# A change to a kernel

A Trainium2 kernel in Tile. Each change is traced through the code before it is run; then its result is given, and at the end why.

## The inputs

From the reference program:

~~~python
D_MODEL = 1024
BATCH = 1
SEQ = 2048
DEPTH = 1
HEAD_DIM = 64
N_HEADS_FOX = D_MODEL // (2 * HEAD_DIM)
N_HEADS_SB = D_MODEL // (2 * HEAD_DIM)
D_FOX = N_HEADS_FOX * HEAD_DIM
D_SB = N_HEADS_SB * HEAD_DIM
D_MIX = D_FOX + D_SB
N_IN = 3 * D_FOX + 3 * D_SB + N_HEADS_FOX
BLOCK_Q = 128
D_FF = int(round(8 * D_MODEL / 3 / 64)) * 64
CONV_WIDTH = 3
N_MOD = 6
EPS = 1e-6
kernel_name = 'hybrid_fox_stickbreaking_convffn_adaln'
_drawn_inputs = setup_inputs
def setup_inputs(seed: int = 0) -> dict:
    key = jax.random.key(seed)
    ks = jax.random.split(key, 16)
    L, D = DEPTH, D_MODEL
    f32 = jnp.float32
    def nrm(k, shape, s):
        return jax.random.normal(k, shape, f32) * s
    return {
        'x': nrm(ks[0], (BATCH, SEQ, D), 1.0),
        'c': nrm(ks[1], (BATCH, D), 1.0),
        'w_ada': nrm(ks[2], (L, D, N_MOD * D), D ** -0.5),
        'b_ada': nrm(ks[3], (L, N_MOD * D), 0.02),
        'g_attn': 1.0 + nrm(ks[4], (L, D), 0.02),
        'w_in': nrm(ks[5], (L, D, N_IN), D ** -0.5),
        'b_fgate': 2.0 + nrm(ks[6], (L, N_HEADS_FOX), 0.5),
        'g_out_fox': 1.0 + nrm(ks[7], (L, D_FOX), 0.02),
        'g_out_sb': 1.0 + nrm(ks[8], (L, D_SB), 0.02),
        'w_out': nrm(ks[9], (L, D_MIX, D), D_MIX ** -0.5),
        'g_mlp': 1.0 + nrm(ks[10], (L, D), 0.02),
        'w_up': nrm(ks[11], (L, D, 2 * D_FF), D ** -0.5),
        'conv_w': nrm(ks[12], (L, CONV_WIDTH, 2 * D_FF), CONV_WIDTH ** -0.5),
        'conv_b': nrm(ks[13], (L, 2 * D_FF), 0.02),
        'w_down': nrm(ks[14], (L, D_FF, D), D_FF ** -0.5),
        'g_final': 1.0 + nrm(ks[15], (D,), 0.02),
    }
def setup_inputs(seed=0):
    import zlib
    import numpy as np
    out = dict(_drawn_inputs(seed))
    spreads = {}
    factors = {'g_attn': 4.805,
     'g_out_fox': 7.924,
     'g_out_sb': 7.462,
     'g_mlp': 4.529,
     'conv_b': 5.551,
     'g_final': 2.85}
    for name, (base, spread) in spreads.items():
        noise = np.random.default_rng([zlib.crc32(name.encode()), seed]).standard_normal(out[name].shape)
        drawn = base * np.exp(spread * noise) if base else spread * noise
        out[name] = __import__('jax').numpy.asarray(drawn.astype(out[name].dtype))
    for name, factor in factors.items():
        out[name] = (out[name] * factor).astype(out[name].dtype)
    return out
~~~

## The kernel

This version passes the check below. Parts that the changes do not touch are left out, as marked.

~~~python
from contextlib import ExitStack, contextmanager, nullcontext
import concourse.bass as bass
import concourse.tile as tile
from concourse import mybir
from concourse._compat import with_exitstack
from concourse.masks import make_identity
F32 = mybir.dt.float32
F32R = mybir.dt.float32r
BF16 = mybir.dt.bfloat16
AF = mybir.ActivationFunctionType
ALU = mybir.AluOpType
PSUM = bass.MemoryType.PSUM
DRAM = bass.MemoryType.DRAM
P = 128
S = 2048
D = 1024
KT = D // P
HD = 64
NH = 8
NPAIR = 8
TB = 512
NTB = S // TB
DFF = 2752
NFULL = DFF // P
REST = DFF - NFULL * P
EPS = 1e-6
BIG = 1e30
@with_exitstack
def kernel_body(ctx: ExitStack, tc: tile.TileContext, x, c, w_ada, b_ada, g_attn, w_in, b_fgate,
# ... lines 30 to 33 left out
    def f(t):
        return t.bitcast(F32)
    def split(hi, lo, src, lo_engine=None):
        nc.scalar.activation(hi, src, AF.Copy)
        (lo_engine or nc.gpsimd).tensor_sub(lo, src, f(hi))
    const = ctx.enter_context(tc.tile_pool(name="const", bufs=1))
    dram = ctx.enter_context(tc.tile_pool(name="dram", bufs=1, space=DRAM))
    hs = [[dram.tile([P, 2, TB], F32, name=f"hs{t}_{k}") for k in range(KT)] for t in range(NTB)]
    os_ = [[dram.tile([P, TB], F32, name=f"os{p}_{t}") for t in range(NTB)] for p in range(NPAIR)]
    hms = [dram.tile([P, KT, 2 * TB], F32, name=f"hm{s}") for s in range(2)]
    gs = [[dram.tile([P if k < NFULL else REST, 2 * TB], F32, name=f"g{k}_{s}") for s in range(2)]
          for k in range(NFULL + 1)]
    wos = [dram.tile([P, 2, D], F32, name=f"wos{k}") for k in range(KT)]
    x1s = [dram.tile([P, D], F32, name=f"x1s{t}") for t in range(S // P)]
# ... lines 48 to 54 left out
    rstd = [dram.tile([2 * NPAIR, TB], F32, name=f"rstd{t}") for t in range(NTB)]
# ... lines 56 to 76 left out
    def rms_scale(pool, xts, tag, junk=None):
# ... lines 78 to 87 left out
        for _ in g:
            pass
    def interleave(main, n, fillers, follow):
        live = [[g, k, 0] for g, k, _ in fillers if g is not None]
        for i, _ in enumerate(main):
            tick()
            follow(i)
            for e in live:
                while e[2] < (i + 1) * e[1] / n:
                    e[2] += 1
                    if next(e[0], StopIteration) is StopIteration:
                        e[2] = 1 << 30
        for g, _, whole in fillers:
            if g is not None and whole:
                drain(g)
    pools = {}
    def open_pool(name, side=None, space=None):
        st = pools[name] = ExitStack()
        kw = dict(space=space) if space is not None else {}
        return st.enter_context(tc.tile_pool(name=name, bufs=1, side=side, reuse_waits="tile", **kw))
# ... lines 108 to 112 left out
    sl_ = open_pool("sl")
# ... lines 114 to 116 left out
    def bank(pool, tag, bufs):
        return pool.tile([P, 512], F32, name=f"ps_{tag}", tag=tag, bufs=bufs)
    pj = lambda: bank(psa, "pj", 2)
    qk = lambda: bank(psb, "qk", 2)
    pt = lambda: bank(psb, "pt", 3)
    pv = lambda: bank(psb, "pv", 1)
    def load_x(tb):
        xts = [px.tile([P, D], F32, name="xt", tag="xt", bufs=4) for _ in range(TB // P)]
        for i, xt in enumerate(xts):
            nc.sync.dma_start(xt, x[tb * TB + i * P:tb * TB + (i + 1) * P, :])
        return xts
# ... lines 128 to 131 left out
    def begin_block(tb):
        blocks.append(load_x(tb))
    def normalize_block(xts):
        junk = f(sb.tile([P, 2, 2 * 2 * P], F32R, name="at", tag="at", bufs=3)).rearrange("p a n -> p (a n)")
        r = rms_scale(px, xts, "a", junk)
        for i, xt in enumerate(xts):
# ... lines 138 to 140 left out
    def load_ada(g):
        for m in range(4):
# ... lines 143 to 149 left out
            elif m < 2:
                w = sb.tile(shape, F32, name="ada", tag="at", bufs=3)
# ... lines 152 to 157 left out
            adas.append(w)
    def load_raw(first, step):
        ws = []
        for m in range(2):
            w = sb.tile([P, 4, 2, P], F32, name="raws", tag="V", bufs=5)
            for k in range(4):
                r = (4 * m + k) * P
                nc.sync.dma_start(w[:, k], w_in[r:r + P, first:first + (step + 1) * P].rearrange(
                    "p (a n) -> p a n", n=P)[:, 0:step + 1:step, :])
# ... lines 167 to 169 left out
    @contextmanager
    def fixed():
        with ExitStack() as order:
            for ins in last.values():
                order.enter_context(tc.issue_after(ins))
            n = len(nc.cur_bb.bb.instructions)
            yield
        for ins in nc.cur_bb.bb.instructions[n:]:
            last[ins.engine] = ins
# ... lines 179 to 181 left out
    with fixed():
# ... lines 183 to 192 left out
    raws = {"qk": next(raw_qk)}
    load_ada(1)
    next(raw_qk)
# ... lines 196 to 198 left out
    raws["v"] = next(raw_v)
    next(raw_v)
# ... lines 201 to 206 left out
    def unpack_rows():
# ... lines 208 to 210 left out
        nc.vector.scalar_tensor_tensor(gba, cols[:, R_BA + KT:R_BA + 2 * KT], 1.0, cols[:, R_GA:R_GA + KT], ALU.add, ALU.mult)
# ... lines 212 to 215 left out
    class mod_cols:
# ... lines 217 to 221 left out
        def add(self, k0, k1):
# ... lines 223 to 225 left out
            for k in range(max(1, k0), k1):
                nc.vector.scalar_tensor_tensor(self.t, self.w[k], cs[:, k:k + 1], self.t, ALU.mult, ALU.add)
        def total(self, *ks):
            for k in ks:
                a, v = (self.t, ones[:, 0:1]) if k is None else (self.w[k], cs[:, k:k + 1])
                b = self.b[:, 4 * len(self.terms):][:, 0:4]
                self.terms.append(k)
                for i in range(4):
                    nc.tensor.matmul(b[:, i:i + 1], a[:, i // 2, i % 2 * P:(i % 2 + 1) * P], v, start=True, stop=True)
        def finish(self):
            g, n = self.g, len(self.terms)
            k2 = slice(2 * g, 2 * g + 2)
            m = sm.tile([P, 4], F32, name="msum", bufs=2)
            nc.vector.tensor_reduce(m, self.b[:, 0:4 * n].rearrange("p (j i) -> p i j", i=4),
                                    mybir.AxisListType.X, ALU.add)
            nc.vector.tensor_add(mod_a[:, 1, k2], m[:, 0:2], cols[:, R_BA + 2 * g:R_BA + 2 * g + 2])
            nc.vector.tensor_mul(m[:, 2:4], m[:, 2:4], cols[:, R_GA + 2 * g:R_GA + 2 * g + 2])
            nc.vector.tensor_add(mod_a[:, 0, k2], m[:, 2:4], gba[:, k2])
    def forget_sums():
# ... lines 245 to 255 left out
        for t in range(NTB):
# ... lines 257 to 259 left out
            nc.vector.tensor_tensor_scan(z, e, e, carry, ALU.add, ALU.bypass)
# ... lines 261 to 263 left out
    def load_w(kind, p):
        base = (0 if kind == "fox" else 3 * 512) + p * P
        def load(tag, kt, first, step):
            if (kind, p) == ("sb", 0):
                raw = raws[tag][kt]
            else:
                raw = sl_.tile([P, 2, P], F32, name=f"raw_{tag}", tag="wraw", bufs=3)
                nc.sync.dma_start(raw, w_in[kt * P:(kt + 1) * P, first:first + (step + 1) * P].rearrange(
                    "p (a n) -> p a n", n=P)[:, 0:step + 1:step, :])
# ... lines 273 to 275 left out
            lo = nc.vector if (kind, p) == ("sb", 0) else None
            split(w[:, 0], w[:, 1], raw, lo)
            if tag == "v" and (kind, p) == ("sb", 0):
                split(w_[:, 0, 2 * P:], w_[:, 1, 2 * P:], wfr[:, kt], lo)
            return w if tag == "qk" else w_
        def load_qk(kt):
            qk_.append(load("qk", kt, base, 4))
        def load_v():
            return [load("v", kt, base + 1024, 1) for kt in range(KT)] if p % 2 == 0 else None
# ... lines 285 to 300 left out
    def load_unit(kind, p, tb, res):
# ... lines 302 to 305 left out
        for h in range(2):
            rows = slice(h * HD, (h + 1) * HD)
            for r in range(2):
                half = slice(r * HD, (r + 1) * HD)
# ... lines 310 to 312 left out
        res.append((Q, K, V))
    def finish_proj(kind, p, tb, aq, w, hts, ak=None):
# ... lines 315 to 318 left out
        nc.scalar.activation(q2[:, 0], aq, AF.Copy, scale=-HD ** -0.5)
        nc.vector.scalar_tensor_tensor(q2[:, 1], aq, -HD ** -0.5, f(q2[:, 0]), ALU.mult, ALU.subtract)
        if direct:
            for h in range(2):
                for r in range(2):
                    nc.sync.dma_start(f(Q[r * HD:(r + 1) * HD, h]), f(q2[h * HD:(h + 1) * HD]))
        else:
            q_ = qs[kind, p, tb] = dram.tile([P, 2, 2, TB], F32, name=f"qk_{kind}{p}_{tb}", bufs=1)
            nc.sync.dma_start(q_[:, 0], f(q2))
        if ak is None:
# ... lines 329 to 333 left out
        k2 = staged()
        split(k2[:, 0], k2[:, 1], ak, nc.vector)
        if direct:
            for h in range(2):
                for r in range(2):
                    nc.sync.dma_start(f(K[r * HD:(r + 1) * HD, h]), f(k2[h * HD:(h + 1) * HD, r]))
        else:
            nc.sync.dma_start(qs[kind, p, tb][:, 1], f(k2))
        yield
        if p % 2 == 0:
# ... lines 344 to 347 left out
            step, width = (1, 2 * P + NH) if forget else (2, 2 * P)
# ... lines 349 to 352 left out
            for i in range(0, 4, step):
                av = pj()
                for t in range(step):
                    tok = slice((i + t) * P, (i + t + 1) * P)
# ... lines 357 to 365 left out
                av = av[:, 0:step * 2 * P].rearrange("p (t e h d) -> p t e h d", t=step, e=2, h=2)
                if kind == "sb":
                    nc.vector.tensor_copy(vr[:, i:i + step], av.rearrange("p t e h d -> p t (e h d)"))
                else:
                    if i == 0:
                        Vs = value_tiles()
                    for e, v in enumerate(Vs):
                        v = v[:, i:i + step]
                        split(v[:, :, :, 0:HD], v[:, :, :, HD:P], av[:, :, e], nc.vector)
# ... lines 375 to 386 left out
        if direct:
            results[kind, p].append((Q, K, V))
# ... lines 389 to 392 left out
    def steps_of_values(g, tb, vr, Vs):
# ... lines 394 to 399 left out
        before = value_tile(2 * g)
# ... lines 401 to 403 left out
        for e, v in enumerate(Vs):
            split(v[:, :, :, 0:HD], v[:, :, :, HD:P], dv[:, :, e])
    def proj(kind, p, tb, w):
        hts = []
        aq = pj()
        for kt in range(KT):
            h = h_tile()
            nc.sync.dma_start(f(h), hs[tb][kt])
            hts.append(h)
# ... lines 413 to 415 left out
        yield from finish_proj(kind, p, tb, aq, w, hts)
    def keep_warm(n):
        for _ in range(n):
            nc.tensor.matmul(warm[:, 0:2 * P], ones, edge[:, 0:2 * P], start=True, stop=True)
    def first_block(w):
        xts = blocks[0]
        with fixed():
            keep_warm(WARM[0])
        for i, xt in enumerate(xts):
            with fixed():
                normalize_block([xt])
        with fixed():
            unpack_rows()
            keep_warm(WARM[1])
        stage = [sb.tile([P, 2, TB], F32, name="xT", tag="K", bufs=5) for _ in range(KT // 2)]
        for kt in range(KT):
            b = pt()
            with fixed():
                for i, xt in enumerate(xts):
                    nc.tensor.transpose(b[:, i * P:(i + 1) * P], xt[:, kt * P:(kt + 1) * P], ident)
                nc.scalar.activation(stage[kt // 2][:, kt % 2], b, AF.Copy)
        aq, ak = pj(), qk()
        hts = []
        def stage_h(kt):
            hf = px.tile([P, TB], F32, name="hf_a", bufs=2)
            nc.scalar.activation(hf, stage[kt // 2][:, kt % 2], AF.Identity, scale=mod_a[:, 0, kt:kt + 1],
                                 bias=mod_a[:, 1, kt:kt + 1])
            h = h_tile()
            split(h[:, 0], h[:, 1], hf, nc.vector)
            nc.sync.dma_start(hs[0][kt], f(h))
            hts.append(h)
# ... lines 447 to 449 left out
        def do(fn, *args):
            with fixed():
# ... lines 452 to 457 left out
        do(ms[0].add, 0, DIRECT)
# ... lines 459 to 461 left out
        for g in range(KT // 2):
            m = ms[g + 1]
            if m:
                do(m.add, 0, 3)
# ... lines 466 to 470 left out
            if m:
                do(m.add, 3, DIRECT)
# ... lines 473 to 478 left out
        with fixed():
            w[1:] = [w[2]()]
        with fixed():
            normalize_block(blocks[1])
        g = finish_proj("sb", 0, 0, aq, w, hts, ak)
        for _ in range(SPLIT):
            next(g)
# ... lines 486 to 488 left out
    def stage_block(tb):
        xts = blocks[tb]
        stages[tb] = []
        for kt in range(KT):
# ... lines 493 to 495 left out
            for i, xt in enumerate(xts):
                nc.tensor.transpose(b[:, i * P:(i + 1) * P], xt[:, kt * P:(kt + 1) * P], ident)
            scale, bias = mod_a[:, 0, kt:kt + 1], mod_a[:, 1, kt:kt + 1]
            if kt % 2:
                nc.vector.tensor_scalar(t[:, 1], b, scale, bias, ALU.mult, ALU.add)
            else:
                nc.scalar.activation(t[:, 0], b, AF.Identity, scale=scale, bias=bias)
            stages[tb].append(t[:, kt % 2])
            yield
    def norm_proj(tb, w):
        if tb > 1:
            yield from stage_block(tb)
        else:
            for _ in range(KT):
# ... lines 510 to 514 left out
        for kt in range(KT):
            h = h_tile()
            split(h[:, 0], h[:, 1], stages[tb][kt], nc.vector if kt % 2 else None)
            nc.sync.dma_start(hs[tb][kt], f(h))
            hts.append(h)
# ... lines 520 to 523 left out
        yield from finish_proj("sb", 0, tb, aq, w, hts)
    def logits(cw, qcols, hl, Q, K):
        b = qk()
        nc.tensor.matmul(b[:, :cw], Q[:, hl, 0, qcols], K[:, hl, :cw], start=True, stop=False)
        marks.append(nc.tensor.matmul(b[:, :cw], Q[:, hl, 1, qcols], K[:, hl, :cw], start=False, stop=True).ins)
        return b
    def weighted(o, kts, blk, V, hl, first, last, diag):
        b = pt()
        at = sb.tile([P, 2, 2 * 2 * P], F32R, name="at", tag="at", bufs=3)
        order = [(1, 0), (0, 0), (0, 1), (1, 1)]
        for i, (kk, qi) in enumerate(order):
            if not (diag and i == 0):
                nc.tensor.transpose(b[:, i * P:(i + 1) * P], blk(kts[kk], qi), ident)
# ... lines 537 to 550 stand in the diff
        for ch in range(n - 1, -1, -1):
            at = []
            for qi in range(2):
                need = min(512, (2 * j + qi + 1) * P - ch * 512)
                b = logits(max(need, 2 * P), slice((qc + qi) * P, (qc + qi + 1) * P), hl, Q, K[ch])
                r = sx.tile([P, 512], F32, name="r", bufs=7)
                a = sx.tile([P, 512], F32, name="a", bufs=7)
                nc.scalar.activation(r[:, :need], b[:, :need], AF.Sigmoid)
                nc.scalar.activation(a[:, :need], b[:, :need], AF.Sigmoid, scale=-1.0)
                if right[qi] is None:
                    nc.gpsimd.affine_select(out=a[:, need - P:need], in_=a[:, need - P:need], pattern=[[-1, P]],
                                            base=-1, channel_multiplier=1, compare_op=ALU.is_ge, fill=0.0)
                rev = a[:, 0:need][:, ::-1]
                nc.vector.tensor_tensor_scan(rev, r[:, 0:need][:, ::-1], rev,
                                             0.0 if right[qi] is None else right[qi][:, 0:1], ALU.mult, ALU.add)
                right[qi] = a
                at.append(a)
            yield
            nk = min(4, 2 * j + 2 - 4 * ch)
            for m in range(0, nk, 2):
                kts = [4 * ch + m, 4 * ch + m + 1]
                weighted(o, kts, lambda kt, qi: at[qi][:, (kt - 4 * ch) * P:(kt - 4 * ch + 1) * P], V, hl,
                         ch == n - 1 and m == 0, ch == 0 and m == nk - 2, kts[0] == 2 * j)
                yield
    def load_sums(p):
        sums = [[], []]
        for t in range(0, NTB, 2):
            for h in range(2):
                b = px.tile([P, D], F32, name="Fb", tag="xt", bufs=4)
                nc.sync.dma_start(b, fs[2 * p + h:2 * p + h + 1, t * TB:(t + 2) * TB].to_broadcast([P, D]))
                sums[h] += [b[:, 0:TB], b[:, TB:D]]
        return sums
    def fox_head(j, qc, hl, Q, K, V, o, Fb, ls):
        n = (2 * j + 2 + 3) // 4
        rows_ = []
        for qi in range(2):
            W = (2 * j + qi + 1) * P
            a = sx.tile([P, S], F32, name="p", bufs=4)
            mn = None
            for ch in range(n):
                need = min(512, W - ch * 512)
                b = logits(max(need, 2 * P), slice((qc + qi) * P, (qc + qi + 1) * P), hl, Q, K[ch])
                sl = slice(ch * 512, ch * 512 + need)
                m2 = sx.tile([P, 1], F32, name="mn", bufs=8)
# ... lines 595 to 602 stand in the diff
                mn = m2
            nc.scalar.activation(a[:, 0:W], a[:, 0:W], AF.Exp, scale=-1.0, bias=mn, accum_out=ls[:, hl, qc + qi:qc + qi + 1])
            rows_.append(a)
            yield
        for m in range(0, 2 * j + 2, 2):
# ... lines 608 to 614 stand in the diff
        for d in deferred:
            d[1] -= n
        while deferred and deferred[0][1] <= 0:
            deferred.pop(0)[0]()
    def attend(kind, p, tb, res, Fbs):
        Q = res[tb][0]
        K = [r[1] for r in res]
        V = [r[2] for r in res]
        oT = sb.tile([P, TB], F32, name="oT", bufs=2)
        last_unit = (kind, p, tb) == units[-1]
        if kind == "fox":
            ls = sx.tile([P, 2, 4], F32, name="ls", bufs=2)
        mp = p if kind == "fox" else p + 4
        def head_var(j2):
            sq = (sx.tile([P, 2 * P], F32, name="sq", bufs=1) if kind == "sb" else
                  px.tile([P, TB], F32, name="sq", tag="z", bufs=2)[:, 0:2 * P])
            cols_ = slice(j2 * 2 * P, (j2 + 1) * 2 * P)
            nc.gpsimd.tensor_mul(sq, oT[:, cols_], oT[:, cols_])
            def reduce():
                b = bank(psd, "t", 2) if last_unit and j2 else pt()
                for t in range(2):
                    nc.tensor.matmul(b[:, 2 * t:2 * t + 2], sq[:, t * P:(t + 1) * P], headsel, start=True, stop=True)
                v = var[tb][:, 2 * j2:2 * j2 + 2, 2 * mp:2 * mp + 2]
                bv = b[:, 0:4].rearrange("p (t h) -> p t h", t=2)
                if kind == "fox":
                    l = ls[:, :, 2 * j2:2 * j2 + 2]
                    nc.vector.scalar_tensor_tensor(l, l, EPS, l, ALU.mult, ALU.mult)
                    nc.vector.scalar_tensor_tensor(v, bv, 1.0 / HD, l.rearrange("p h t -> p t h"), ALU.mult, ALU.add)
                else:
                    nc.vector.tensor_scalar(v, bv, 1.0 / HD, EPS, ALU.mult, ALU.add)
            deferred.append([reduce, 13])
        for j2 in range(2):
            j = 2 * tb + j2
            for hl in range(2):
                o = pv()
                if kind == "sb":
                    yield from sb_head(j, 2 * j2, hl, Q, K, V, o)
# ... lines 652 to 658 stand in the diff
        yield
    def fold_out(gt):
        for kt in range(KT):
            raw = wide()
            nc.sync.dma_start(raw, w_out[kt * P:(kt + 1) * P, :])
            for n in range(2):
                sl = slice(n * TB, (n + 1) * TB)
                nc.vector.scalar_tensor_tensor(raw[:, sl], raw[:, sl], cols[:, R_GF + kt:R_GF + kt + 1], gt[:, sl],
                                               ALU.mult, ALU.mult)
                w = h_tile()
                split(w[:, 0], w[:, 1], raw[:, n * TB:(n + 1) * TB])
                nc.sync.dma_start(wos[kt][:, :, n * TB:(n + 1) * TB], f(w))
                yield
    def late_mod():
        cr = f(h_tile())[0:2 * NFULL + 1].rearrange("p a (b n) -> p (a b) n", b=4)[:, 0:4]
        for k in range(4):
            src = conv_w[k] if k < 3 else conv_b[0]
            for i in range(2):
                base = i * DFF
                nc.sync.dma_start(cr[i * NFULL:(i + 1) * NFULL, k],
                                  src[base:base + NFULL * P].rearrange("(t p) -> t p", p=P))
                nc.sync.dma_start(cr[2 * NFULL:2 * NFULL + 1, k, i * REST:(i + 1) * REST],
                                  src[base + NFULL * P:base + DFF].rearrange("(t p) -> t p", t=1))
# ... lines 682 to 687 left out
        for part, gate in late:
            wsum = wide()
            for kt in range(KT):
                w = wide()
                nc.sync.dma_start(w, w_ada[kt * P:(kt + 1) * P, part * D:(part + 1) * D])
                for n in range(0, D, 512):
                    sl = slice(n, n + 512)
                    if kt == 0:
                        nc.gpsimd.tensor_scalar_mul(wsum[:, sl], w[:, sl], cs[:, 0:1])
                    else:
                        nc.scalar.activation(w[:, sl], w[:, sl], AF.Copy, scale=cs[:, kt:kt + 1])
                        nc.gpsimd.tensor_add(wsum[:, sl], wsum[:, sl], w[:, sl])
                yield
            if gate is not None:
                gt = wide()
                nc.sync.dma_start(gt, b_ada[0:1, part * D:(part + 1) * D].to_broadcast([P, D]))
# ... lines 704 to 708 left out
                if gate == 0:
                    yield from fold_out(gt)
# ... lines 711 to 719 left out
        nc.vector.scalar_tensor_tensor(mod_m[:, 0], mod_m[:, 0], 1.0, cols[:, R_GM:R_GM + KT], ALU.add, ALU.mult)
        yield
    units = [(k, p, tb) for k in ("sb", "fox") for p in range(4) for tb in range(NTB)]
    weights = {}
    results = {}
    def proj_gen(u):
        kind, p, tb = u
        if tb == 0:
            weights[kind, p] = load_w(kind, p)
            results[kind, p] = []
# ... lines 730 to 733 left out
        kind, p, tb = u
# ... lines 735 to 738 left out
        kind, p, tb = u
# ... lines 740 to 742 left out
    projected = [0, 1]
    def project():
        for u in units[1:]:
            for _ in proj_gen(u):
                projected[0] += 1
                yield
            projected[1] += 1
    ahead = project()
# ... lines 751 to 754 left out
    def pace(i):
        n = attend_steps(units[i])
        due = sum(proj_steps(u) for u in units[:i + 2])
        total = sum(proj_steps(u) for u in units)
        done = sum(weight(u) for u in units[START:i])
        span = sum(weight(u) for u in units[START:STOP])
        base = sum(proj_steps(u) for u in units[:START + 1])
        first = projected[0]
        for m in range(1, n + 1):
            yield max(first + (due - first) * min(1.0, m / (0.8 * n)),
                      base + (total - base) * (done + weight(units[i]) * m / n) / span if i >= START else 0)
    LAG, ENDQ = 12, 16
    LATE, PER = 12, 3
    START, STOP = 3, 30
    HT = 2 * P
    NU = S // HT
    mixes = {u: [] for u in range(NU)}
    wo = [[] for _ in range(NPAIR)]
    def head_root(tb):
        v = var[tb].rearrange("p t h -> p (t h)")
        nc.scalar.activation(v, v, AF.Sqrt)
        nc.vector.reciprocal(v, v)
# ... lines 777 to 803 stand in the diff
        return [t[:, 0], t[:, 1]]
    def out_matmuls(u, b, t, n, pp):
        for p in (2 * pp, 2 * pp + 1):
            for i, (a, bb) in enumerate(((0, 0), (0, 1), (1, 0))):
                nc.tensor.matmul(b, mixes[u][p][:, a, t * P:(t + 1) * P], wo[p][n][:, bb],
                                 start=p == 0 and i == 0, stop=p == NPAIR - 1 and i == 2)
    def add_out(b, xt, n):
        nc.vector.tensor_add(xt[:, n * 512:(n + 1) * 512], b, xt[:, n * 512:(n + 1) * 512])
    def load_res(u, t, xt):
        row = u * HT + t * P
        nc.sync.dma_start(xt, x[row:row + P, :])
    def big4(name):
        return big.tile([P, 2, TB], F32R, name=name, tag="big", bufs=20)
    def halves(t):
        return [t[:, i].rearrange("p (w n) -> p w n", w=2) for i in range(2)]
# ... lines 819 to 860 stand in the diff
            return pool.tile([P, 2, HT], F32, name="hf_m", tag="hf", bufs=3)
        return px.tile([P, TB], F32, name="hf_m", tag="hf_a", bufs=2).rearrange("p (k n) -> p k n", k=2)
    class finish_out:
        def __init__(self, u, xts, pool):
            self.u, self.xts, self.pool = u, xts, pool
            self.ss = pool.tile([P, 2], F32, name="ss_m", bufs=2)
        def square(self, t, junk):
            nc.scalar.activation(junk, self.xts[t], AF.Square, accum_out=self.ss[:, t:t + 1])
        def scale(self):
            nc.scalar.activation(self.ss, self.ss, AF.Sqrt, bias=epsc, scale=1.0 / D)
            nc.vector.reciprocal(self.ss, self.ss)
            for t, xt in enumerate(self.xts):
                nc.vector.tensor_scalar_mul(xt, xt, self.ss[:, t:t + 1])
        def turn(self, k2, b):
            for k in range(2):
                kt = 2 * k2 + k
                for t, xt in enumerate(self.xts):
                    nc.tensor.transpose(b[:, (2 * k + t) * P:(2 * k + t + 1) * P], xt[:, kt * P:(kt + 1) * P], ident)
        def modulate(self, k2, b):
            hf = hf_tile(self.pool)
            for k in range(2):
# ... lines 882 to 888 stand in the diff
    ends = {}
    weights["sb", 0], results["sb", 0] = load_w("sb", 0), []
    first_block(weights["sb", 0])
    load_unit(*units[0], results["sb", 0])
    loaded_units = [1]
    close_pool("mod")
    sx = open_pool("sx", side="right")
    lm = late_mod()
    Fbs = None
    tail = None
    big = orp = None
    for i, u in enumerate(units):
        kind, p, tb = u
        nxt = units[i + 1] if i + 1 < len(units) else None
        if u == ("sb", 1, 0):
            forget_sums()
            next(lm)
        if u == ("fox", 0, 0):
            tick(1 << 20)
            close_pool("sx")
            sx = open_pool("fx", side="right")
        if i == 14 or (kind == "fox" and tb == 0 and p):
            Fbs = load_sums(p if kind == "fox" else 0)
        n = attend_steps(u)
        if i >= len(units) - 2:
# ... lines 914 to 925 stand in the diff
                with tc.issue_after(marks[max(0, len(marks) - 1 - LAG)]) if START <= i < ENDQ else nullcontext():
                    if next(ahead, 1) is not None:
                        break
# ... lines 929 to 935 stand in the diff
    ORDER = {1: [(t, n, 2 * h + q) for h in range(2) for t in range(2) for n in range(2) for q in range(2)],
             NU - 1: [(t, n, q) for n in range(2) for t in range(2) for q in range(4)]}
    TURN = [(t, n, q) for t in range(2) for n in range(2) for q in range(4)]
    banks = {}
    def chunk(u, c):
        t, n, q = ORDER.get(u, TURN)[c]
        if (t, n) not in banks:
            banks[t, n] = bank(psc, "bc", 2) if u == 1 and t == 0 else bank(psd, "o", 4)
        with fixed():
            out_matmuls(u, banks[t, n], t, n, q)
        return t, n, q
# ... lines 947 to 958 stand in the diff
        head_root(2)
        ends[0].scale()
    close_pool("psb")
    psd = open_pool("psd", space=PSUM)
# ... lines 963 to 983 stand in the diff
        chunk(1, c)
        if c == 4:
            tick(1 << 20)
        with fixed():
            for fn in jobs.get((1, c), ()):
                fn()
    close_pool("fx", "px", "sb")
    ho = open_pool("hop0", side="right")
    wp = open_pool("wup", side="right")
    up_ = open_pool("up", side="right")
    def res_tile(t):
        return up_.tile([P, SB + 2], F32, name="x1y", tag="y", bufs=3)[:, 0:SB] if t == 0 else up_.tile(
            [P, SB], F32, name="x1u", tag="u", bufs=3)
    def odd_tiles():
        for _ in range(4):
            yield up_.tile([P, 2, HT], F32R, name="mixs", tag="snap", bufs=4)
        yield from two(up_.tile([P, SB + 2], F32R, name="mixy", tag="y", bufs=3))
        yield from two(up_.tile([P, SB], F32R, name="mixu", tag="u", bufs=3))
    def load_rows(u):
        res[u] = [res_tile(t) for t in range(2)]
# ... lines 1004 to 1013 stand in the diff
        xhs[j] = ho.tile([P, 2, SB], F32, name="xh", bufs=2)
        for i in range(2):
            nc.sync.dma_start(xhs[j][:, i], hms[sblk][:, j + i * NK])
    def h_operands(j, sub):
        xh = xhs[j]
        tt = ho.tile([P, 2, TB], F32, name="tt", bufs=1)
        t4 = wp.tile([P, TB], F32, name="t4", tag="ws", bufs=3)
# ... lines 1021 to 1023 left out
        def put(s, src):
# ... lines 1025 to 1028 left out
            else:
                t = big4("op")
            split(t[:, 0], t[:, 1], src, nc.vector)
# ... lines 1032 to 1051 left out
    def load_up(col_sets):
        raw = wp.tile([P, KT, P], F32, name="wuraw", bufs=3)
        at = 0
        for col, n in col_sets:
            nc.sync.dma_start(raw[:, :, at:at + n], w_up[:, col:col + n].rearrange("(k p) n -> p k n", p=P))
            at += n
        return raw
    def w_split(s):
        w = wp.tile([P, 2, NK, P], F32R, name="wu", bufs=7)
        split(w[:, 0], w[:, 1], s, nc.vector)
# ... lines 1062 to 1078 left out
        yield w_split(a12)
        yield w_split(a22)
    first = {}
    def raw_first():
        first["raw"] = load_pair(0)
        first["gen"] = w_operands(0, first["raw"])
        first["ws"] = []
# ... lines 1086 to 1094 stand in the diff
    job(5, 2, load_h, 0, 1)
    for c in range(2, 16, 2):
        job(5, c, lambda: next(hgen[0]))
    job(5, 6, raw_first)
    for c in range(1, 14, 2):
        job(6, c, split_first)
    job(6, 2, load_h, 0, 2)
    for u in range(1, NU):
        if u > 1:
            job(u, 0, rows_done, u - 1, 1)
            job(u, 0, lambda u=u: ends[u - 1].scale())
        if u > 1:
            for k2 in range(4):
                job(u, 6 + 2 * k2, lambda u=u, k2=k2: turn_rows(u - 1, k2, bank(psd, "t", 2)))
# ... lines 1109 to 1117 stand in the diff
            t, n, q = chunk(u, c)
            with fixed():
                if ORDER.get(u, TURN)[c + 1:c + 2] != [(t, n, q + 1)] and (u > 1 or q in (3,)):
                    add_out(banks.pop((t, n)), res[u][t], n)
                for fn in jobs.get((u, c), ()):
                    fn()
    close_pool("orp")
    spare = open_pool("spare")
    def bank_a():
        return bank(psd, "o", 4)
    def bank_c():
        return bank(psd, "t", 2)
# ... lines 1130 to 1133 left out
    def snap():
        return up_.tile([P, TB], F32, name="snap", bufs=4)
    def y_tile():
        return up_.tile([P, SB + 2], F32, name="y", bufs=3)
    T0, T1 = slice(2, TB + 2), slice(TB + 2, SB + 2)
    def pair_first(ws, yg, yv, after):
        banks = [bank(psd, "o", 4), bank(psd, "o", 4), bank(psd, "o", 4), bank(psd, "o", 4),
                 bank(psd, "t", 2), bank(psd, "t", 2), bank(psc, "bc", 2)]
        for j in range(NK):
            for s in (1, 4, 6, 0, 2, 5, 3):
                product(banks[s], ws[s], obs[j][s], j, j == 0, j == NK - 1)
            if j == 1 and after is not None:
# ... lines 1146 to 1148 left out
        nc.scalar.activation(p1, b1, AF.Copy)
# ... lines 1150 to 1156 left out
    def pair(ws, nxt, yg, yv):
        def run(b, s, first):
            for j in range(NK):
                product(b, ws[s], obs[j][s], j, first and j == 0, j == NK - 1)
            if nxt is not None:
                later.append(next(nxt))
# ... lines 1163 to 1166 left out
        nc.scalar.activation(p1, a, AF.Copy)
# ... lines 1168 to 1172 left out
        nc.scalar.activation(yg[:, T0], a, AF.Copy)
# ... lines 1174 to 1183 left out
    def conv_tile(y, idx, sblk):
# ... lines 1185 to 1189 left out
        u = up_.tile([P, SB], F32, name="u", bufs=3)
        nc.scalar.activation(u, y[:, 2:SB + 2], AF.Identity, scale=conv[:, 2, idx:idx + 1],
                             bias=conv[:, 3, idx:idx + 1])
        nc.vector.scalar_tensor_tensor(u, y[:, 1:SB + 1], conv[:, 1, idx:idx + 1], u, ALU.mult, ALU.add)
        nc.vector.scalar_tensor_tensor(u, y[:, 0:SB], conv[:, 0, idx:idx + 1], u, ALU.mult, ALU.add)
        return u
    def finish_last():
        rows_done(NU - 1, 1)
        ends[NU - 1].scale()
        for k2 in range(4):
            turn_rows(NU - 1, k2, bank(psc, "bc", 2))
    halo = up_.tile([P, 2 * NFULL + 1, 2], F32, name="halo")
    for sblk in range(2):
        after = None
# ... lines 1204 to 1210 left out
        else:
            gen = w_operands(0)
            ws = []
            for j in range(NK):
                load_h(sblk, j)
                drain(h_operands(j, nc.gpsimd))
                ws.extend(next(gen) for _ in range(2 if j < 3 else 1))
        for ci in range(NFULL):
            nxt = w_operands(ci + 1) if ci + 1 < NFULL else None
            yg, yv = y_tile(), y_tile()
            if ci == 0:
                pair_first(ws, yg, yv, after)
                ws = list(nxt)
            else:
                ws = pair(ws, nxt, yg, yv)
# ... lines 1226 to 1238 left out
        nc.scalar.activation(p1, a, AF.Copy)
# ... lines 1240 to 1243 left out
        nc.scalar.activation(y[:, T0], a, AF.Copy)
# ... lines 1245 to 1248 left out
        sg = up_.tile([P, SB], F32, name="u", bufs=3)
# ... lines 1250 to 1254 left out
    def load(k, tb):
# ... lines 1256 to 1263 left out
        split(w[:, 0], w[:, 1], wraw, nc.vector)
        if n == P:
            split(g[:, 0], g[:, 1], graw)
        else:
            nc.scalar.activation(g[:, 0], graw, AF.Copy)
# ... lines 1269 to 1275 left out
    for tb in range(NTB):
        if tb == 0:
            nc.sync.dma_start(gm, gate_m)
            nc.sync.dma_start(gf, g_final.rearrange("(o n) -> o n", o=1).to_broadcast([P, D]))
        banks = [[bank(psd, "o", 4) for _ in range(2)] for _ in range(2)]
        banks += [[bank(psd, "t", 2) for _ in range(2)], [bank(psc, "bc", 2) for _ in range(2)]]
        def step(k, g, w, t, n):
# ... lines 1283 to 1286 left out
        tail = []
        for k in range(NKD):
            g, w = load(k, tb)
            if k >= NKD - LAST:
                tail.append((k, g, w))
                continue
            for t in range(4):
                for n in range(2):
                    step(k, g, w, t, n)
        for t in range(4):
            row = tb * 4 + t
            xt = de.tile([P, D], F32, name="xo", bufs=4)
            nc.sync.dma_start(xt, x1s[row])
            ss = de.tile([P, 2], F32, name="sl_f", bufs=4)
            r = de.tile([P, 1], F32, name="r_f", bufs=4)
            for n in range(2):
                sl = slice(n * TB, (n + 1) * TB)
                for k, g, w in tail:
                    step(k, g, w, t, n)
                y = de.tile([P, TB], F32, name="yo", bufs=4)
                nc.vector.tensor_mul(y, banks[t][n], gm[:, sl])
                nc.vector.tensor_add(xt[:, sl], xt[:, sl], y)
                junk = de.tile([P, TB], BF16, name="junk_f", bufs=2)
                nc.scalar.activation(junk, xt[:, sl], AF.Square, accum_out=ss[:, n:n + 1])
# ... lines 1311 to 1313 left out
            for n, q in enumerate((nc.sync, nc.scalar)):
                sl = slice(n * TB, (n + 1) * TB)
                nc.vector.scalar_tensor_tensor(xt[:, sl], xt[:, sl], r, gf[:, sl], ALU.mult, ALU.mult)
                q.dma_start(out[row * P:(row + 1) * P, sl], xt[:, sl])
    close_pool("end", "down", "psd", "psc")
_INS = ['x', 'c', 'w_ada', 'b_ada', 'g_attn', 'w_in', 'b_fgate', 'g_out_fox', 'g_out_sb', 'w_out', 'g_mlp', 'w_up',
        'conv_w', 'conv_b', 'w_down', 'g_final']
def kernel(**inputs):
# ... lines 1322 to 1324 left out
    from concourse import mybir as _mybir
    from concourse.bass_utils import run_bass_kernel_spmd as _run
    nc = _bacc.Bacc("TRN2", target_bir_lowering=False, num_devices=1, dynamic_dma_scratch_size=1024)
    arrays, args = {}, []
    for name in _INS:
        a = _np.ascontiguousarray(inputs[name])
        arrays[f"in_{name}_dram"] = a
        args.append(nc.dram_tensor(f"in_{name}_dram", a.shape, _mybir.dt.from_np(a.dtype), kind="ExternalInput").ap())
    args.append(nc.dram_tensor("out_dram", (1, S, D), F32, kind="ExternalOutput").ap())
# ... lines 1334 to 1336 left out
    return r.results[0]["out_dram"]
~~~

## The check

Each version is built for the chip and then run in the instruction-level simulator with its race detector on. The run must end, and the outputs must be finite and agree with the reference within bounds. A version can fail by a data race, a semaphore race, a deadlock, NaN or inf, wrong values, a read of memory that it has not written, or a refusal by the build. The simulator fills memory that was never written with NaN and refuses most reads of bytes that still belong to an earlier tile. Tile gives a tile its slot at its first write; tiles of one tag take their slots in the order in which the code first writes them, while other ready work may be reordered; a deadlock over slots is found when the kernel is built. The race detector takes semaphore waits and drains, with what follows from them, as order. Queue order serves between TensorE's matmuls and transposes, except in the row-tile case below; on another engine it does not order a compute instruction's write after an earlier compute instruction's read, whatever the distance. It also counts as data races, when nothing orders them, two engines on one PSUM bank and 32-partition quadrant, reads included; two matmuls from different row tiles of one tiling mode into one bank and quadrant; and two Pool instructions in which different Q7 cores both read or both write the same 16 partitions, the cores being counted from each operand's start partition. A wait on an engine's compute instruction covers its earlier compute instructions. Most reads of SBUF or PSUM bytes last written under another tensor's name are refused, padding included.

## Change 1, to the kernel above

~~~diff
--- before.py
+++ after.py
@@ -537,14 +537,15 @@
         lo = P if diag else 0
         if diag:
             nc.scalar.activation(at[:, :, 0:P], edge[:, 0:2 * P].rearrange("p (a n) -> p a n", n=P), AF.Copy)
-        nc.scalar.activation(at[:, 0, lo:], b[:, lo:], AF.Copy)
-        nc.vector.tensor_sub(at[:, 1, lo:], b[:, lo:], f(at[:, 0, lo:]))
+        copies = [nc.scalar.activation(at[:, 0, lo:], b[:, lo:], AF.Copy).ins,
+                  nc.vector.tensor_sub(at[:, 1, lo:], b[:, lo:], f(at[:, 0, lo:])).ins]
         for kk, kt in enumerate(kts):
             for w in range(2):
                 rhs = at[:, w].rearrange("p (s q) -> p s q", q=P)[:, 0:4:3, :] if kk else at[:, w, P:3 * P]
                 m = nc.tensor.matmul(o[:, 0:2 * P], V[kt // 4][:, kt % 4, hl, :], rhs,
                                      start=first and kk == 0 and w == 0, stop=last and kk == 1 and w == 1)
         sums.append(m.ins)
+        step[:] = [m.ins] + copies
     def sb_head(j, qc, hl, Q, K, V, o):
         n = (2 * j + 2 + 3) // 4
         right = [None, None]
@@ -595,8 +596,9 @@
                 add = Fb[ch]
                 if ch == n - 1:
                     add = px.tile([P, TB], F32, name="Fd", tag="hf_a", bufs=2)
-                    nc.gpsimd.affine_select(out=add[:, :need], in_=Fb[ch][:, :need], pattern=[[-1, need]],
-                                            base=need - P, channel_multiplier=1, compare_op=ALU.is_ge, fill=BIG)
+                    mask[:] = [nc.gpsimd.affine_select(
+                        out=add[:, :need], in_=Fb[ch][:, :need], pattern=[[-1, need]], base=need - P,
+                        channel_multiplier=1, compare_op=ALU.is_ge, fill=BIG).ins]
                 nc.vector.tensor_tensor_reduce(out=a[:, sl], in0=b[:, :need], in1=add[:, :need], scale=1.0,
                                                scalar=3e38 if mn is None else mn, op0=ALU.add, op1=ALU.min,
                                                accum_out=m2)
@@ -608,7 +610,7 @@
             weighted(o, [m, m + 1], lambda kt, qi: rows_[qi][:, kt * P:(kt + 1) * P], V, hl, m == 0, m == 2 * j,
                      m == 2 * j)
             yield
-    sums = []
+    sums, step, mask = [], [], []
     deferred = []
     marks = []
     def tick(n=1):
@@ -652,7 +654,7 @@
                 else:
                     yield from fox_head(j, 2 * j2, hl, Q, K, V, o, Fbs[hl], ls)
                 o2 = sb.tile([HD, 2 * P], F32, name="o2", bufs=2)
-                nc.scalar.activation(o2, o[HD:P, 0:2 * P], AF.Copy)
+                step[1] = nc.scalar.activation(o2, o[HD:P, 0:2 * P], AF.Copy).ins
                 nc.vector.tensor_add(oT[hl * HD:(hl + 1) * HD, j2 * 2 * P:(j2 + 1) * 2 * P], o[0:HD, 0:2 * P], o2)
             head_var(j2)
         nc.sync.dma_start(os_[mp][tb], oT)
@@ -777,27 +779,28 @@
     def head_scale(tb, b, pool):
         v = var[tb].rearrange("p t h -> p (t h)")
         nc.tensor.transpose(b[0:8 * NPAIR, 0:P], v, ident)
-        r = pool.tile([P, HT], F32, name="rs", tag="r", bufs=2)[0:8 * NPAIR, 0:P] if pool is orp else pool.tile(
-            [8 * NPAIR, P], F32, name="rs", bufs=1)
+        r = hf_tile(pool)[0:8 * NPAIR, 0, 0:P]
         nc.vector.tensor_copy(r, b[0:8 * NPAIR, 0:P])
         for t in range(4):
             nc.sync.dma_start(rstd[tb][:, t * P:(t + 1) * P], r[2 * NPAIR * t:2 * NPAIR * (t + 1)])
     blends = [(u, p) for u in range(NU) for p in range(NPAIR)]
     fetched = []
-    def fetch(n):
-        while len(fetched) < min(n, len(blends)):
-            u, p = blends[len(fetched)]
-            tb, sl = u // 2, slice((u % 2) * HT, (u % 2 + 1) * HT)
-            o = orp.tile([P, HT], F32, name="o", bufs=3)
-            nc.sync.dma_start(o, os_[p][tb][:, sl])
-            r = orp.tile([P, HT], F32, name="r", bufs=2)
-            nc.sync.dma_start(r, rstd[tb][2 * p:2 * p + 2, sl].rearrange("h (d n) -> h d n", d=1).to_broadcast(
-                [2, HD, HT]))
-            fetched.append((o, r))
-    def blend(u, p, m):
-        o, r = fetched[u * NPAIR + p]
-        nc.gpsimd.tensor_mul(o, o, r)
-        split(m[:, 0], m[:, 1], o, nc.vector)
+    rooms = {}
+    def fetch(u, p):
+        while len(fetched) <= min(u * NPAIR + p, len(blends) - 1):
+            u_, p_ = blends[len(fetched)]
+            tb, sl = u_ // 2, slice((u_ % 2) * HT, (u_ % 2 + 1) * HT)
+            m = next(rooms[u_])
+            nc.sync.dma_start(f(m[:, 1]), os_[p_][tb][:, sl])
+            r = orp.tile([P, HT], F32, name="r", bufs=5)
+            for h in range(2):
+                nc.sync.dma_start(r[h * HD:(h + 1) * HD],
+                                  rstd[tb][2 * p_ + h:2 * p_ + h + 1, sl].to_broadcast([HD, HT]))
+            fetched.append((m, r))
+    def blend(u, p):
+        m, r = fetched[u * NPAIR + p]
+        nc.gpsimd.tensor_mul(r, r, f(m[:, 1]))
+        split(m[:, 0], m[:, 1], r, nc.vector)
         mixes[u].append(m)
     def two(t):
         t = t[:, 0:D].rearrange("p (a w n) -> p a w n", a=2, w=2)
@@ -819,42 +822,52 @@
     def even_tiles():
         while True:
             yield from halves(big4("mix"))
-    def tail_steps():
-        fetch(2)
-        tiles = even_tiles()
-        blend(0, 0, next(tiles))
+    @contextmanager
+    def behind():
+        with ExitStack() as order:
+            for ins in step + mask:
+                order.enter_context(tc.issue_after(ins))
+            yield
+    def first_mix():
+        rooms[0] = even_tiles()
+        fetch(0, 4)
         for n in range(2):
             for p in range(NPAIR):
                 wo[p].append(big4(f"wo{p}_{n}"))
-        for p in range(NPAIR):
-            if p:
-                blend(0, p, next(tiles))
-            for q in range(2):
-                k, n = (2 * p + q) % NPAIR, (2 * p + q) // NPAIR
-                nc.sync.dma_start(f(wo[k][n]), wos[k][:, :, n * TB:(n + 1) * TB])
-            fetch(p + 3)
+        for i in range(13):
+            if i < 8:
+                for p in (2 * i % NPAIR, 2 * i % NPAIR + 1):
+                    nc.sync.dma_start(f(wo[p][i // 4]), wos[p][:, :, i // 4 * TB:(i // 4 + 1) * TB])
+            if i >= 5:
+                with behind():
+                    blend(0, i - 5)
+                if i < 8:
+                    fetch(0, i)
             yield
+    def first_out():
         xts = [f(sb.tile([P, 2, TB], F32R, name="x0", tag="K", bufs=5)).rearrange("p a n -> p (a n)"),
                f(sb.tile([P, 4, 2, P], F32R, name="x0", tag="V", bufs=5)).rearrange("p a b n -> p (a b n)")]
         q = sb.tile([P, 2, 2, TB], F32R, name="mixq", tag="Q", bufs=2)
+        rooms[1] = (q[:, p // 2, p % 2].rearrange("p (w n) -> p w n", w=2) if p < 4 else next(rooms[0])
+                    for p in range(NPAIR))
         for t in range(2):
             load_res(0, t, xts[t])
-        for p in range(4):
-            blend(1, p, q[:, p // 2, p % 2].rearrange("p (w n) -> p w n", w=2))
-            fetch(8 + p + 3)
-            yield
+        fetch(1, 3)
         for _ in range(IDLE):
             yield
         for t in range(2):
             for n in range(2):
                 b = bank(psc, "bc", 2)
                 for pp in range(4):
-                    with tc.issue_after(sums[-1]):
+                    with behind():
                         out_matmuls(0, b, t, n, pp)
                     yield
-                add_out(b, xts[t], n)
+                with behind():
+                    add_out(b, xts[t], n)
+                    blend(1, 2 * t + n)
             nc.sync.dma_start(x1s[t], xts[t])
         res[0] = xts
+        fetch(1, 7)
         yield
     def hf_tile(pool):
         if pool is not sx:
@@ -882,7 +895,7 @@
                 kt = 2 * k2 + k
                 nc.scalar.activation(hf[:, k], b[:, k * HT:(k + 1) * HT], AF.Identity, scale=mod_m[:, 0, kt:kt + 1],
                                      bias=mod_m[:, 1, kt:kt + 1])
-            nc.sync.dma_start(hms[self.u // 4][:, 2 * k2:2 * k2 + 2, self.u % 4 * HT:(self.u % 4 + 1) * HT], hf)
+            nc.scalar.dma_start(hms[self.u // 4][:, 2 * k2:2 * k2 + 2, self.u % 4 * HT:(self.u % 4 + 1) * HT], hf)
     SB = 2 * TB
     IDLE = 6
     res = {}
@@ -914,12 +927,16 @@
             head_root(i - len(units) + 2)
             head_scale(i - len(units) + 2, pt(), sx)
         if nxt is None:
+            tail = first_out()
+        if i == len(units) - 2:
+            for _ in ahead:
+                projected[0] += 1
             drain(lm)
             close_pool("sl", "psa")
             psc = open_pool("psc", side="right", space=PSUM)
             big = open_pool("big")
             orp = open_pool("orp")
-            tail = tail_steps()
+            tail = first_mix()
         goals = list(pace(i))
         def follow(m):
             while projected[0] < goals[min(m, n - 1)]:
@@ -929,7 +946,7 @@
             if nxt and projected[1] > i + 1 and loaded_units[0] == i + 1:
                 loaded_units[0] += 1
                 load_unit(*nxt, results[nxt[:2]])
-        interleave(attend(kind, p, tb, results[kind, p], Fbs), n, [(lm if i >= LATE else None, PER, False), (tail, 13 + 16 + IDLE, True)], follow)
+        interleave(attend(kind, p, tb, results[kind, p], Fbs), n, [(lm if i >= LATE else None, PER, False), (tail, 17 + IDLE if nxt is None else 13, True)], follow)
         while nxt and loaded_units[0] == i + 1:
             next(ahead, None)
             follow(n)
@@ -947,12 +964,10 @@
     for c in range(4):
         with tc.issue_after(sums[2 * c - 8]):
             chunk(1, c)
-    tiles = even_tiles()
     for p in range(4, NPAIR):
         with fixed():
-            blend(1, p, next(tiles))
-            fetch(8 + p + 3)
-    with fixed(), tc.issue_after(sums[-1]):
+            blend(1, p)
+    with fixed(), behind():
         ends[0] = finish_out(0, res[0], sx)
         for t in range(2):
             ends[0].square(t, f(sx.tile([P, S], F32R, name="junk_m", tag="p", bufs=4))[:, 0:D])
@@ -963,21 +978,24 @@
     def turn_rows(u, k2, b):
         ends[u].turn(k2, b)
         ends[u].modulate(k2, b)
-    def blend_next(u, p, tiles):
-        blend(u, p, next(tiles))
-        fetch(u * NPAIR + p + 3)
+    def blend_next(u, p):
+        blend(u, p)
+        if p + 5 < NPAIR:
+            fetch(u, p + 5)
     def second_tiles():
-        for _ in range(2):
-            yield from halves(big4("mix"))
+        for _ in range(4):
+            yield next(rooms[0])
         t = ho.tile([P, 2, SB], F32R, name="mixh", tag="xh", bufs=2)
         for i in range(2):
             yield from two(t[:, i])
     jobs = {}
     def job(u, c, fn, *args):
         jobs.setdefault((u, c), []).append(lambda: fn(*args))
-    tiles = second_tiles()
+    rooms[2] = second_tiles()
+    job(1, 4, fetch, 2, 3)
+    job(1, 8, fetch, 2, 7)
     for p in range(NPAIR):
-        job(1, 4 + p * 3 // 2, blend_next, 2, p, tiles)
+        job(1, (6, 7, 8, 9, 11, 12, 13, 14)[p], blend, 2, p)
     for k2 in range(4):
         job(1, 4 + k2, lambda k2=k2: turn_rows(0, k2, bank(psd, "t", 2)))
     for c in range(4, 8):
@@ -1004,10 +1022,10 @@
         for t, xt in enumerate(res[u]):
             load_res(u, t, xt)
     def rows_done(u, t):
-        nc.sync.dma_start(x1s[2 * u + t], res[u][t])
         if t == 0:
             ends[u] = finish_out(u, res[u], up_)
         ends[u].square(t, up_.tile([P, D], BF16, name="junk_m", tag="hf", bufs=3))
+        nc.scalar.dma_start(x1s[2 * u + t], res[u][t])
     NK = KT // 2
     xhs = {}
     def load_h(sblk, j):
@@ -1086,9 +1104,9 @@
     def split_first():
         first["ws"].append(next(first["gen"]))
     load_rows(1)
-    job(1, 13, lambda: head_scale(2, bank(psd, "t", 2), orp))
+    job(1, 13, lambda: head_scale(2, bank(psd, "t", 2), up_))
     job(3, 1, head_root, 3)
-    job(3, 5, lambda: head_scale(3, bank(psc, "bc", 2), orp))
+    job(3, 5, lambda: head_scale(3, bank(psc, "bc", 2), up_))
     hgen = []
     job(4, 13, load_h, 0, 0)
     job(4, 15, lambda: hgen.append(h_operands(0, nc.gpsimd)))
@@ -1109,9 +1127,10 @@
         if u + 1 < NU:
             job(u, 13, load_rows, u + 1)
             if u > 1:
-                tiles = odd_tiles() if u % 2 == 0 else even_tiles()
+                rooms[u + 1] = odd_tiles() if u % 2 == 0 else even_tiles()
+                job(u, 0, fetch, u + 1, 4)
                 for p in range(NPAIR):
-                    job(u, 2 * p, blend_next, u + 1, p, tiles)
+                    job(u, 3 + p * 3 // 2, blend_next, u + 1, p)
         job(u, 9 if u not in ORDER else 12, rows_done, u, 0)
     for u in range(1, NU):
         for c in range(8 if u == 1 else 0, 16):
~~~

### Trace

1. Hunks, in order.
   - `weighted`: records the last matmul, the ACT copy and the DVE subtract in `step`.
   - `fox_head`: records the `affine_select` in `mask`.
   - The lists are created.
   - `attend`: puts the `o2` copy in `step[1]`.
   - `head_scale`: `r` now comes from `hf_tile(pool)`. `fetch`/`blend`: the `o` tile disappears, `os_` lands in `m[:, 1]`, `r` has bufs=5, and `rooms` supplies the m tiles.
   - `tail_steps` splits into `first_mix` (unit 30) and `first_out` (unit 31).
   - The `hms` store moves to the ACT queue.
   - The main loop closes `sl`/`psa` and opens `psc`/`big`/`orp` one unit earlier.
   - Chunk section: blends for u=1, `rooms[2]`, jobs (1,c).
   - `rows_done`: square first, then an ACT DMA.
   - `head_scale` for tb 2 and 3 uses `up_`.
   - Later u: `fetch(u+1,4)` at c=0, blends at `3 + p*3//2`.

2. Names. Does a later `step` clash with the list? `def step(k, g, w, t, n)` rebinds it in the down loop, after every `weighted` and `behind` call. In `finish_proj`, `step, width =` is local. `step[1] =` in `attend` follows a `weighted` call of the same head, so the list has three entries. `mask` is filled by fox heads before unit 30. No clash.

3. Generator counts. `first_mix` yields 13, matching 13. `first_out` yields 6 + 16 + 1 = 23 = `17 + IDLE`. At unit 31 `tail` is replaced, and the unit 30 tail was marked whole, so it was drained. `wo` loads: i=0..3 give n=0 with p pairs 0,1 to 6,7; i=4..7 give n=1. All 16 tiles are written.

4. Earlier closing of `sl`/`psa`. Can a projection still need them? `for _ in ahead` and `drain(lm)` run first. Any step still left would be counted twice in `projected[0]`, which would only satisfy `follow` sooner. `projected[1]` is at its end value of 32 > 31, so `load_unit` of unit 31 runs inside unit 30. Its tile lines are left out; Q, K and V tags are seen in `sb`, and nothing printed puts it in `sl`.

5. Inputs of `first_mix` at unit 30. `os_[p][0]` for the last fox pair is stored by unit 28. `head_root(0)` and `head_scale(0, pt(), sx)` precede the `if`, so `rstd[0]` is written before `fetch(0,4)` reads it. u=2 and u=3 use `rstd[1]`, written at unit 31's start; `fetch(2,3)` is at (1,4). u=4 is fetched at (3,0), after `head_scale(2)` at (1,13). u=6 is fetched at (5,0), after (3,5). Ordered through tracked DRAM tiles.

6. `hf_tile`. With `sx` it gives `[P, 2, 256]` of px tag `hf_a`, and `[0:64, 0, 0:128]` fits. With `up_` it gives tag `hf`, bufs=3; `up_` is open by (1,13). Every element of `r` that is DMA'd is first written by `tensor_copy`.

7. `blend` data flow. The DMA writes `f(m[:,1])`; Pool reads it and r and writes r. ACT writes `m[:,0]` from r, and DVE writes `m[:,1] = r - m[:,0]`. The overwrite of `m[:,1]` is a WAR against Pool, which gets a semaphore because the tile is tracked. All operands are SBUF at partition 0, so Q7 shares match. The two-row broadcast is now two DMAs to `r[h*HD:(h+1)*HD]`, with the same values as before.

8. `big` slots (20). u=0: 8 halves = 4 tiles, plus 16 `wo` = 20. u=1 p 4..7 takes 2 more at `fetch(1,7)`, after all u=0 matmuls are traced; 4 tiles are releasable. `rooms[2]` takes 2 at (1,4): all four used. u=4 takes 3 at (3,0) and the last at (3,4), from tiles of u=1 and u=2, whose matmuls are past. u=6 at (5,0) reuses u=4's, released after (4,15). No overrun. The choice of pool in `put` is left out, but the peak of 20 during u=5 existed before.

9. `up_` slots (3 each for y and u). At (2,0): y holds res[1], res[2] and the new `mixy` = 3. `load_rows(3)` at (2,13) needs res[1], last used by `turn_rows` at (2,12). At (4,0): res[3], res[4], and `mixy(5)` takes `mixy(3)`'s slot, free after (3,15). At (6,0) the same holds. `snap`: 4 tiles, previous set read through (u-1,13). `mixh` takes one xh slot at (1,8), when `ho` is already open, since jobs c=4..7 ran before it opened; it is done before `load_h(0,0)` at (4,13).

10. r slots (5). `fetch(0,4)` takes 5. i=5: blend 0, then fetch 5; i=6 and 7 likewise; never more than 5 live. `fetch(1,3)` takes 4; `fetch(1,7)` follows blends 0..3. Later u: after blend p, tiles p+1..p+5 = 5. Now (1,8): `fetch(2,7)` is registered before `blend(2,2)`. Blends 0 and 1 are done at 6 and 7, so r2 and r3 are live and four more are asked: 6 > 5. Is this a deadlock?

11. Follow r7's DMA. It needs r2's slot, released by Pool, ACT and DVE instructions of `blend(2,2)`, traced later in the same `fixed()` block. `fixed()` adds edges only per engine, to the last instruction of earlier blocks; r7's DMA is on SP. The blend's instructions depend on m2 and r2, loaded at c=4, and on earlier Pool/ACT/DVE work. None depends on the SP DMA of r7. Ready work may be placed ahead of a first write that waits for a slot, so the blend goes first and the slot frees. Later SP instructions wait behind r7, but the blend needs none of them. No cycle.

12. `behind()` edges point only to instructions traced earlier, and the blends inside take no new slot. `add_out` behind the last DVE step likewise. `x0` tiles start at unit 31: the K tag has 5 slots with 4 in use. `mixq` takes the Q slot of unit 30. The edges cannot close a loop.

13. ACT-queue DMAs. The `hms` store follows ACT writes of `hf`; completion, not queue order, is needed, and tile tracking supplies the wait. The `x1s` store waits for `add_out` on DVE, which depends on PE alone; the later scaling of xt waits for that DMA. Plain copies from ACT are HWDGE, as the Trainium skill's DMA page allows.

14. Readiness. `chunk(1,0..3)` uses p 0..3, blended in `first_out`. p 4..7 are blended before c=8. u=2 blends end at (1,14), before `chunk(2,0)`. Later blends end at c=13. PSUM banks keep their tags; `psc` takes the space of `psa`, closed in the same place.

15. Weighing. No certain fault is found. The riskiest new access is the write of r7 at (1,8) with five r slots; it closes because `blend(2,2)` has no edge to the SP queue in `fixed()`. The residual risk is that slot wait and the hidden tiles of `load_unit`. The forecast is a pass.

Verdict before the run: it passes the check (chance of passing: 77 in 100).

### Result

The version passed the check.

## Why change 1 passed

A near version deadlocked:

~~~text
DeadlockException: Deadlock detected!
Tile rs_20206 (needed by I-20207, InstTensorCopy from kernel.py::784) is waiting for a slot of tag 'r' of pool 'orp' (bufs=5); all of that tag's slots are held by r_20143, r_20147, r_20152, r_20180, r_20195.
If the tiles on a line above must be live at the same time, raise bufs= for their tag or give some of them another tag.
  line 1354, in kernel: with _tile.TileContext(nc, schedule_with_timeline_sim=True) as tc:
~~~

From that version to this one:

~~~diff
--- before.py
+++ after.py
@@ -780,6 +780,5 @@
         v = var[tb].rearrange("p t h -> p (t h)")
         nc.tensor.transpose(b[0:8 * NPAIR, 0:P], v, ident)
-        r = pool.tile([P, HT], F32, name="rs", tag="r", bufs=5)[0:8 * NPAIR, 0:P] if pool is orp else pool.tile(
-            [8 * NPAIR, P], F32, name="rs", bufs=1)
+        r = hf_tile(pool)[0:8 * NPAIR, 0, 0:P]
         nc.vector.tensor_copy(r, b[0:8 * NPAIR, 0:P])
         for t in range(4):
@@ -1106,7 +1105,7 @@
         first["ws"].append(next(first["gen"]))
     load_rows(1)
-    job(1, 13, lambda: head_scale(2, bank(psd, "t", 2), orp))
+    job(1, 13, lambda: head_scale(2, bank(psd, "t", 2), up_))
     job(3, 1, head_root, 3)
-    job(3, 5, lambda: head_scale(3, bank(psc, "bc", 2), orp))
+    job(3, 5, lambda: head_scale(3, bank(psc, "bc", 2), up_))
     hgen = []
     job(4, 13, load_h, 0, 0)
~~~

The easiest place to break is `head_scale(3, …)` at job (3, 5). At (3, 0) `fetch(4, 4)` makes five `r` tiles. `blend_next` at (3, 3) and (3, 4) frees two and fetches two more, so r2 to r6 hold all five slots of tag `r`. The next blend is at (3, 6).

In the near version `head_scale` took its tile from that tag too. Its first write is `nc.vector.tensor_copy(r, b[0:8 * NPAIR, 0:P])`, the InstTensorCopy of the message, and it waits for a slot. r2 is freed only after the DVE subtract in `split(m[:, 0], m[:, 1], r, nc.vector)`. The code's `fixed()` queues each later block's DVE work behind the last DVE instruction of the earlier ones, and so behind the waiting copy. That closes a cycle.

The message lists five `r_` holders, three numbered close together and two later. That fits r2 to r4 and then r5 and r6. It does not name the job, so (3, 5) is likely. At (1, 13) only r7 would be live.

Here `r = hf_tile(pool)[0:8 * NPAIR, 0, 0:P]` with `up_` uses tag `hf`, bufs=3. That tag's other printed users are `hf_m` and `junk_m`, which do not wait for a later blend. The rule comes from `fixed()` in the code and from the slot message.

On a chip. No chip run of this version is shown, and a pass in the simulator leaves that open.

The trace in hindsight. The forecast was right. Steps 10 and 11 came closest: they counted six `r` tiles against five slots at (1, 8) and closed it because the waiting write is an SP DMA on which `blend(2, 2)` does not depend. The pass agrees. Step 6 checked the shape and opening time of the `hf` tile but not why `rs` must leave tag `r`, so the DVE cycle at (3, 5) was not examined.

Step 13 is false in "which depends on PE alone": `add_out` also reads `xt`, loaded by `load_res` on SP.

Step 4 leaned on unprinted lines of `load_unit`, and step 8 on those of `put` and on an unprinted "peak of 20". The result settles that slots suffice in this build.

To carry over. When a helper shares a slot tag with prefetched tiles inside blocks of forced engine order, count the live tiles at its job, and check whether the instruction that frees a slot is queued behind the helper's first write on the same engine.
